# Separating the key and query norm chains in the GDN unit, and moving the first two tiles of the next block's normed input into the unit's step loop

A Trainium2 kernel in raw Bass, reviewed for correctness before it was run.

## The reference

~~~python
import jax, jax.numpy as jnp
from jax import lax
import numpy as np
D_MODEL = 1024
BATCH = 1
SEQ = 2048
DEPTH = 1
CHUNK = 64
RET_HEADS = 4
RET_DK = 128
RET_DV = 128
GDN_HEADS = 4
GDN_DK = 128
GDN_DV = 128
CONV_WIDTH = 4
D_FF = 4 * D_MODEL
ROPE_BASE = 10000.0
NORM_EPS = 1e-6
RET_QK_W = RET_HEADS * RET_DK
RET_W = RET_HEADS * RET_DV
GDN_QK_W = GDN_HEADS * GDN_DK
GDN_W = GDN_HEADS * GDN_DV
MIX_W = RET_W + GDN_W
CONV_CH = 2 * GDN_QK_W + GDN_W
D_IN = 2 * RET_QK_W + 2 * RET_W + 2 * GDN_QK_W + 2 * GDN_W + 2 * GDN_HEADS
N_MOD = 6
kernel_name = "hybrid_retention_gdn_adaln_block"
def rmsnorm(x, w):
    xf = x.astype(jnp.float32)
    y = xf * lax.rsqrt(jnp.mean(xf * xf, axis=-1, keepdims=True) + NORM_EPS)
    return (y * w.astype(jnp.float32)).astype(x.dtype)
def modulate(h, shift, scale):
    return h * (1.0 + scale[:, None, :]) + shift[:, None, :]
def l2norm(x):
    return x * lax.rsqrt(jnp.sum(x * x, axis=-1, keepdims=True) + NORM_EPS)
def rotary(x, positions):
    d = x.shape[-1]
    inv = ROPE_BASE ** (-jnp.arange(0, d, 2, dtype=jnp.float32) / d)
    ang = positions[:, None] * inv[None, :]
    cos = jnp.cos(ang)[None, :, None, :]
    sin = jnp.sin(ang)[None, :, None, :]
    x1, x2 = jnp.split(x, 2, axis=-1)
    return jnp.concatenate([x1 * cos - x2 * sin, x1 * sin + x2 * cos], axis=-1)
def causal_depthwise_conv(x, w):
    ch = x.shape[-1]
    return lax.conv_general_dilated(
        x, w[:, None, :], window_strides=(1,), padding=[(CONV_WIDTH - 1, 0)],
        dimension_numbers=("NWC", "WIO", "NWC"), feature_group_count=ch)
def to_chunks(x):
    b, t, h, d = x.shape
    return x.reshape(b, t // CHUNK, CHUNK, h, d).transpose(0, 3, 1, 2, 4)
def from_chunks(x):
    b, h, n, c, d = x.shape
    return x.transpose(0, 2, 3, 1, 4).reshape(b, n * c, h, d)
def retention_chunkwise(q, k, v):
    n_heads = q.shape[1]
    log_gamma = jnp.log(1.0 - 2.0 ** (-5.0 - jnp.arange(n_heads, dtype=jnp.float32)))
    j = jnp.arange(CHUNK, dtype=jnp.float32)
    intra_decay = jnp.exp(log_gamma[:, None, None] * jnp.abs(j[:, None] - j[None, :]))
    scores = jnp.einsum("bhncd,bhnsd->bhncs", q, k) * intra_decay[None, :, None]
    o_intra = jnp.einsum("bhncs,bhnsv->bhncv", scores, v)
    q_dec = q * jnp.exp(log_gamma[:, None] * (j + 1.0)[None, :])[None, :, None, :, None]
    k_dec = k * jnp.exp(log_gamma[:, None] * (CHUNK - 1.0 - j)[None, :])[None, :, None, :, None]
    chunk_decay = jnp.exp(log_gamma * CHUNK)[None, :, None, None]
    def step(state, xs):
        qd, kd, vc = xs
        o = jnp.einsum("bhcd,bhdv->bhcv", qd, state)
        state = state * chunk_decay + jnp.einsum("bhcd,bhcv->bhdv", kd, vc)
        return state, o
    b, h, _, _, dk = q.shape
    s0 = jnp.zeros((b, h, dk, v.shape[-1]), jnp.float32)
    xs = (jnp.moveaxis(q_dec, 2, 0), jnp.moveaxis(k_dec, 2, 0), jnp.moveaxis(v, 2, 0))
    _, o_cross = lax.scan(step, s0, xs)
    return o_intra + jnp.moveaxis(o_cross, 0, 2)
def gated_delta_rule_chunked(q, k, v, g, beta):
    gc = jnp.cumsum(g, axis=-1)
    idx = jnp.arange(CHUNK)
    tril = idx[:, None] >= idx[None, :]
    strict = idx[:, None] > idx[None, :]
    diff = gc[..., :, None] - gc[..., None, :]
    decay = jnp.exp(jnp.where(tril, diff, -jnp.inf))
    kk = jnp.einsum("bhncd,bhnsd->bhncs", k, k)
    lower = jnp.where(strict, beta[..., :, None] * kk * decay, 0.0)
    eye = jnp.eye(CHUNK, dtype=jnp.float32)
    rhs = jnp.concatenate([beta[..., None] * v, beta[..., None] * k * jnp.exp(gc)[..., None]], axis=-1)
    a_mat = jnp.broadcast_to(eye, lower.shape) + lower
    sol = lax.linalg.triangular_solve(a_mat, rhs, left_side=True, lower=True, unit_diagonal=True)
    dv = v.shape[-1]
    u, w = sol[..., :dv], sol[..., dv:]
    attn = jnp.einsum("bhncd,bhnsd->bhncs", q, k) * decay
    q_g = q * jnp.exp(gc)[..., None]
    g_last = gc[..., -1]
    k_dec = k * jnp.exp(g_last[..., None] - gc)[..., None]
    def step(state, xs):
        qg, at, uc, wc, kd, gl = xs
        v_new = uc - jnp.einsum("bhcd,bhdv->bhcv", wc, state)
        o = jnp.einsum("bhcd,bhdv->bhcv", qg, state) + jnp.einsum("bhcs,bhsv->bhcv", at, v_new)
        state = state * jnp.exp(gl)[:, :, None, None] + jnp.einsum("bhcd,bhcv->bhdv", kd, v_new)
        return state, o
    b, h, _, _, dk = q.shape
    s0 = jnp.zeros((b, h, dk, dv), jnp.float32)
    xs = tuple(jnp.moveaxis(t, 2, 0) for t in (q_g, attn, u, w, k_dec, g_last))
    _, o = lax.scan(step, s0, xs)
    return jnp.moveaxis(o, 0, 2)
def token_mix(proj, positions, conv_w, a_log, dt_bias, ret_norm_w, gdn_norm_w):
    b, t, _ = proj.shape
    sizes = (RET_QK_W, RET_QK_W, RET_W, RET_W, GDN_QK_W, GDN_QK_W, GDN_W, GDN_W, GDN_HEADS, GDN_HEADS)
    cuts = np.cumsum(sizes)[:-1].tolist()
    rq, rk, rv, rg, gq, gk, gv, gz, ga, gb = jnp.split(proj, cuts, axis=-1)
    rq = rotary(rq.reshape(b, t, RET_HEADS, RET_DK), positions)
    rk = rotary(rk.reshape(b, t, RET_HEADS, RET_DK), positions) * (RET_DK ** -0.5)
    rv = rv.reshape(b, t, RET_HEADS, RET_DV)
    ro = from_chunks(retention_chunkwise(to_chunks(rq), to_chunks(rk), to_chunks(rv)))
    mu = jnp.mean(ro, axis=-1, keepdims=True)
    var = jnp.mean(jnp.square(ro - mu), axis=-1, keepdims=True)
    ro = ((ro - mu) * lax.rsqrt(var + NORM_EPS)).reshape(b, t, RET_W) * ret_norm_w
    ret_out = ro * jax.nn.silu(rg)
    qkv = jax.nn.silu(causal_depthwise_conv(jnp.concatenate([gq, gk, gv], axis=-1), conv_w))
    gq, gk, gv = jnp.split(qkv, [GDN_QK_W, 2 * GDN_QK_W], axis=-1)
    gq = l2norm(gq.reshape(b, t, GDN_HEADS, GDN_DK)) * (GDN_DK ** -0.5)
    gk = l2norm(gk.reshape(b, t, GDN_HEADS, GDN_DK))
    gv = gv.reshape(b, t, GDN_HEADS, GDN_DV)
    beta = jax.nn.sigmoid(gb)
    g = -jnp.exp(a_log) * jax.nn.softplus(ga + dt_bias)
    n = t // CHUNK
    g_c = g.reshape(b, n, CHUNK, GDN_HEADS).transpose(0, 3, 1, 2)
    beta_c = beta.reshape(b, n, CHUNK, GDN_HEADS).transpose(0, 3, 1, 2)
    go = from_chunks(gated_delta_rule_chunked(to_chunks(gq), to_chunks(gk), to_chunks(gv), g_c, beta_c))
    go = go * lax.rsqrt(jnp.mean(go * go, axis=-1, keepdims=True) + NORM_EPS) * gdn_norm_w
    gdn_out = go.reshape(b, t, GDN_W) * jax.nn.silu(gz)
    return jnp.concatenate([ret_out, gdn_out], axis=-1)
def setup_inputs(seed: int = 0) -> dict:
    key = jax.random.key(seed)
    ks = jax.random.split(key, 20)
    f32 = jnp.float32
    nrm = lambda k, shape, s: jax.random.normal(k, shape, f32) * s
    dt = jnp.exp(jax.random.uniform(ks[7], (DEPTH, GDN_HEADS), f32, np.log(1e-3), np.log(1e-1)))
    return {
        "x": nrm(ks[0], (BATCH, SEQ, D_MODEL), 1.0),
        "c": nrm(ks[1], (BATCH, D_MODEL), 1.0),
        "ada_w": nrm(ks[2], (DEPTH, D_MODEL, N_MOD * D_MODEL), 0.5 * D_MODEL ** -0.5),
        "ada_b": nrm(ks[3], (DEPTH, N_MOD * D_MODEL), 0.02),
        "norm_mix_w": 1.0 + nrm(ks[4], (DEPTH, D_MODEL), 0.02),
        "w_in": nrm(ks[5], (DEPTH, D_MODEL, D_IN), D_MODEL ** -0.5),
        "conv_w": nrm(ks[6], (DEPTH, CONV_WIDTH, CONV_CH), CONV_WIDTH ** -0.5),
        "a_log": jnp.log(jax.random.uniform(ks[8], (DEPTH, GDN_HEADS), f32, 1.0, 16.0)),
        "dt_bias": dt + jnp.log(-jnp.expm1(-dt)),
        "ret_norm_w": 1.0 + nrm(ks[9], (DEPTH, RET_W), 0.02),
        "gdn_norm_w": 1.0 + nrm(ks[10], (DEPTH, GDN_DV), 0.02),
        "w_out": nrm(ks[11], (DEPTH, MIX_W, D_MODEL), MIX_W ** -0.5),
        "norm_mlp_w": 1.0 + nrm(ks[12], (DEPTH, D_MODEL), 0.02),
        "w_ff1": nrm(ks[13], (DEPTH, D_MODEL, D_FF), D_MODEL ** -0.5),
        "w_ff2": nrm(ks[14], (DEPTH, D_FF, D_MODEL), D_FF ** -0.5),
        "norm_final_w": 1.0 + nrm(ks[15], (D_MODEL,), 0.02),
    }
def reference(x, c, ada_w, ada_b, norm_mix_w, w_in, conv_w, a_log, dt_bias, ret_norm_w,
              gdn_norm_w, w_out, norm_mlp_w, w_ff1, w_ff2, norm_final_w):
    t = x.shape[1]
    positions = jnp.arange(t, dtype=jnp.float32)
    f32 = jnp.float32
    for l in range(DEPTH):
        mod = jax.nn.silu(c) @ ada_w[l] + ada_b[l]
        shift_a, scale_a, gate_a, shift_m, scale_m, gate_m = jnp.split(mod, N_MOD, axis=-1)
        h = modulate(rmsnorm(x, norm_mix_w[l]), shift_a, scale_a)
        proj = (h @ w_in[l]).astype(f32)
        mixed = token_mix(proj, positions, conv_w[l].astype(f32), a_log[l].astype(f32),
                          dt_bias[l].astype(f32), ret_norm_w[l].astype(f32),
                          gdn_norm_w[l].astype(f32)).astype(x.dtype)
        x = x + gate_a[:, None, :] * (mixed @ w_out[l])
        h = modulate(rmsnorm(x, norm_mlp_w[l]), shift_m, scale_m)
        x = x + gate_m[:, None, :] * (jnp.square(jax.nn.relu(h @ w_ff1[l])) @ w_ff2[l])
    return rmsnorm(x, norm_final_w)
_drawn_inputs = setup_inputs
def setup_inputs(seed=0):
    import zlib
    import numpy as np
    out = dict(_drawn_inputs(seed))
    spreads = {}
    factors = {'norm_mix_w': 8.0,
     'a_log': 2.884,
     'ret_norm_w': 28.47,
     'gdn_norm_w': 27.304,
     'norm_mlp_w': 21.592,
     'norm_final_w': 7.884}
    for name, (base, spread) in spreads.items():
        noise = np.random.default_rng([zlib.crc32(name.encode()), seed]).standard_normal(out[name].shape)
        drawn = base * np.exp(spread * noise) if base else spread * noise
        out[name] = __import__('jax').numpy.asarray(drawn.astype(out[name].dtype))
    for name, factor in factors.items():
        out[name] = (out[name] * factor).astype(out[name].dtype)
    return out
~~~

## The kernel before

This version passed the check below.

Parts that the change does not touch are left out, as marked.

~~~python
from contextlib import ExitStack
import numpy as np
import concourse.bass as bass
from concourse import mybir
ACT = mybir.ActivationFunctionType
ALU = mybir.AluOpType
AX = mybir.AxisListType
F32 = mybir.dt.float32
F32R = mybir.dt.float32r
P = 128
D = 1024
SEQ = 2048
NT = 512
NB = SEQ // NT
KT = D // P
HEADS = 4
SUB = NT // P
CHUNK = 64
FF = 4 * D
EPS = 1e-6
DK = 128
TAPS = 4
HIST = TAPS - 1
UNIT = 8
GK, GQ, GV, RK, RQ, RV, RG, GZ = range(UNIT)
FFG = 4
NG = FF // P // FFG
TILES_PER_BLOCK = HEADS * UNIT + KT + NG * 2 * FFG
NRAW = 2
HALVES = 4
LEVELS = 7
PAR_MASK = 32
PAR = PAR_MASK + P
(C_RETW, C_GDNW, C_QDEC, C_KDEC, C_SDEC) = range(12, 17)
SEMAPHORES = """
const_in lmask_in cs_in par_in mod_par_in host_consts
raw0 raw1 w_hi w_lo w_used
ada0 ada1 ada2 ada3 silu_c ada_sums mod_cols mod_ready
sq_ready sq_added colsum_ready ms_ready rstd_ready diag_ready row_ready row_kept xn_ready
hf_ready h_hi h_lo
t_turned u_turned
wg_split gate_rows gate_copied gate_out gate_steps gate_exp
proj_evac out_evac ff1_relu ff1_evac hid_hi hid_lo ff2_evac
unit_start front_start conv_steps tanh_k tanh_q tanh_v tanh_rg tanh_gz y_k y_q y_v y_rg y_gz
swap_k swap_q rot_cos_k rot_sin_k rot_cos_q rot_sin_q rot_k rot_q
gstrict d_out gc_out d_exp gc_exp d_mask beta_d
rt_out kdec_r v_r s_out s_masked r_upd r_cross r_state
gt_out sqk_ready sqq_ready ss_steps nk_ready k_nat kt_out kt_ready v_nat
kk_out attn_ready lt_ready lvl_mask u_first t_first_out t_ready x_out x_ready y_out t_next u_next
negc_ready gfac gvar rvar sr_kept silu_v mod_steps gates_done kd_ready ks_out r_ready tr_out vnew_ready upd_out g_state o2_out
ro_steps rsq rpow ro_t go_steps gsq gpow go_t
mix_r mix_g state_kept
o_ready o_dma0 o_dma1 o_dma2 o_dma3 x1_in
""".split()
def build(nc, xT, w_all, w_gate, ada_w, c_col, ada_b, norms, par, masks, cos, sin, gate_par, out):
    ctx = ExitStack()
    with ctx:
        def sb(name, shape, dt=F32):
            return ctx.enter_context(nc.sbuf_tensor(name, shape, dt))
        S = {n: ctx.enter_context(nc.semaphore(n)) for n in SEMAPHORES}
        hT = sb("hT", [P, 2, KT, NT], F32R)
        mT = sb("mT", [P, 2, KT, NT], F32R)
# ... lines 63 to 65 left out
        hidden_ctx = nc.sbuf_tensor("hid", [P, 2, 2, FFG, NT], F32R)
        hid = hidden_ctx.__enter__()
        hidden_ctx.__exit__(None, None, None)
        mixing = sb("mixing", [P, 16, NT])
        (yk, sqk, sqq, gs, LT, orr, th, swp,
         yq, yv, knat, kT, vnat, Dm, attn, og) = (mixing[:, i, :] for i in range(16))
        T, U, X, Lm, bD = yk, yv, sqk, sqq, gs
        conv_at = {GK: yk, GQ: LT, GV: orr}
        tanh_at = {GK: th, GQ: sqk, GV: sqq}
        pg = sb("pg", [P, 3, HIST + NT])
        pr = sb("pr", [P, 5, NT])
# ... lines 77 to 79 left out
        io = sb("io", [P, 4, NT])
        row1 = sb("row1", [P, NT])
        cs = sb("cs", [P, 2, NT])
        consts = sb("consts", [P, 4, P])
# ... lines 84 to 90 left out
        Sr = sb("Sr", [P, P])[:, :]
        Sg = sb("Sg", [P, P])[:, :]
        hist = sb("hist", [P, HEADS, 3 * HIST])
        rv_ = sb("rvv", [P, 2, P])
        small = sb("small", [P, 256])
        ab = sb("ab", [P, 48 + 7 * KT + 8 + 48])
        wg = sb("wg", [P, KT, 8])
        wgs = sb("wgs", [P, 2, KT, 8], F32R)
        ident, ones, upper, strict = (consts[:, i, :] for i in range(4))
        mod = ab[:, 0:48]
        A1, B1, GA, A2, B2, GM, WF = (ab[:, 48 + i * KT:48 + (i + 1) * KT] for i in range(7))
        ccol = ab[:, 104:112]
        adab = ab[:, 112:160]
        nrm = small[:, 0:24]
        gpar = small[:, 24:32]
        mhalf = small[:, 240:248]
        ms, rstd = small[:, 36:40], small[:, 40:44]
        negA = small[:, 44:48]
        eg = small[:, 48:60]
        negc = small[:, 60:64]
        ssk, ssq, nk, nq = (small[:, 64 + 4 * i:68 + 4 * i] for i in range(4))
        ss, nkq = small[:, 64:72], small[:, 72:80]
        rme, rva, rrs = (small[:, 80 + 4 * i:84 + 4 * i] for i in range(3))
        gva, grs, gfa, gtm = (small[:, 92 + 4 * i:96 + 4 * i] for i in range(4))
        gx, gu, gz_, gp, gq_ = (small[:, 112 + 16 * i:128 + 16 * i] for i in range(5))
        gbt = small[:, 192:208]
        scol = small[:, 208:216]
        stmp = small[:, 216:224]
        acc = ctx.enter_context(nc.psum_tensor("acc", [P, 2, 512], F32))
        pm = ctx.enter_context(nc.psum_tensor("pm", [P, 6, 512], F32))
        bA, bB, bC, bD_, bE, bF = (pm[:, i, :] for i in range(6))
        block = ctx.enter_context(nc.Block())
        def sub(ap, t):
            return ap[:, t * P:(t + 1) * P]
        def by_sub(ap):
            return ap.rearrange("p (t c) -> p t c", t=SUB)
        def over_tokens(col4):
            return col4.unsqueeze(2).to_broadcast([P, SUB, P])
        def over_subs(m):
            return m.unsqueeze(1).to_broadcast([P, SUB, P])
        sqrow, dg = row1[:, :], io[:, 2, :]
        gateT = io[:, 3, :]
        def tile_of(b, phase_tile):
# ... lines 134 to 142 left out
        LEAD = KT
        def norm_no(b, which):
            return 1 + 3 * b + which
        RAWSEM = (S["raw0"], S["raw1"])
        ADASEM = (S["ada0"], S["ada1"], S["ada2"], S["ada3"])
        ada_at = [k % 4 for k in range(KT)] + [k % 3 for k in range(2 * KT)]
        ada_turn = [ada_at[:k].count(ada_at[k]) for k in range(3 * KT)]
        OSEM = (S["o_dma0"], S["o_dma1"], S["o_dma2"], S["o_dma3"])
        GSTEPS = 19
# ... lines 152 to 201 left out
        def _(e):
# ... lines 203 to 242 left out
            def project(q, pt, s, hn=None):
                i, k = s // KT, s % KT
                if k == 0:
                    e.wait_ge(S["proj_evac"], pt + i - 1)
                if hn is not None and i == 0:
                    e.wait_ge(S["h_lo"], KT * hn + k + 1)
                step(q + i // 4, i % 4, k // 4, k % 4, hT[:, :, k, :], acc[:, i % 2, :], k == 0, k == KT - 1)
            def mix(b, u, n, s):
                if s == 8:
                    e.wait_ge(S["row_kept"], 2 * b)
                    e.wait_ge(S["gstrict"], n + 1)
                    e.wait_ge(S["unit_start"], 4 * n + 1)
# ... lines 255 to 293 left out
                if s == 17:
                    e.wait_ge(S["kt_ready"], n + 1)
                    e.wait_ge(S["v_nat"], n + 1)
                    e.wait_ge(S["sqq_ready"], n + 1)
                    four(bB, kT, kT)
                    four(bF, kT, yq).then_inc(S["kk_out"], 1)
# ... lines 300 to 302 left out
                if 22 <= s <= 42 and s % 4 == 2:
# ... lines 304 to 307 left out
                    else:
                        e.wait_ge(S["t_next"], (LEVELS - 2) * n + l - 1)
                        turn(bF, T).then_inc(S["t_turned"], 1)
                    four(bE, Lm, T).then_inc(S["x_out"], 1)
                if 24 <= s <= 44 and s % 4 == 0:
                    l = (s - 24) // 4 + 1
                    e.wait_ge(S["x_ready"], (LEVELS - 1) * n + l)
                    if l > 1:
                        e.wait_ge(S["u_turned"], (LEVELS - 2) * n + l - 1)
                    else:
                        e.wait_ge(S["attn_ready"], n + 1)
# ... lines 319 to 358 left out
            def lead(q, pt):
                for s in range(LEAD):
                    project(q, pt, s)
            def unit(b, u, n, q, pt, first=LEAD, hn=None, norm=False):
                for s in range(first, UNIT * KT):
                    if q is not None:
# ... lines 365 to 393 left out
            def block_of_tokens(b, last):
# ... lines 395 to 398 left out
                n, q = b * HEADS + HEADS - 1, quarter_of(b, (HEADS - 1) * UNIT)
                unit(b, HEADS - 2, n - 1, quarter_of(b, (HEADS - 2) * UNIT), proj_of(b, HEADS - 2), norm=not last)
                turned_out(n - 1)
                if last:
                    unit(b, HEADS - 1, n, None, None)
                else:
                    e.wait_ge(S["row_kept"], 2 * b + 1)
                    unit(b, HEADS - 1, n, q, proj_of(b, HEADS - 1), first=0, hn=1 + 2 * b)
                e.wait_ge(S["mix_r"], 3 * HEADS * (b + 1))
# ... lines 408 to 419 left out
                for j in range(1, KT):
                    if j >= 2:
                        e.wait_ge(S["out_evac"], KT * b + j - 1)
                    for k in range(KT):
                        out_step(b, last, j, k)
                stats(norm_no(b, 1) - last)
                def ff1(q, g, par, after):
                    for i in range(FFG):
# ... lines 428 to 433 left out
                        for k in range(KT):
                            if after == "out" and i == 0:
                                e.wait_ge(S["h_lo"], KT * (2 + 2 * b - last) + k + 1)
                            step(q, i, k // 4, k % 4, mT[:, :, k, :], acc[:, i % 2, :], k == 0, k == KT - 1)
# ... lines 438 to 456 left out
                if not last:
                    e.wait_ge(S["ff2_evac"], 2 * NG * FFG * (b + 1) - 1)
                    lead(quarter_of(b + 1, 0), proj_of(b + 1, 0))
                stats(norm_no(b, 2) - last)
            with e.Fori(0, NB - 1) as b:
                block_of_tokens(b, False)
            block_of_tokens(NB - 1, True)
        @block.scalar
        def _(e):
# ... lines 466 to 480 left out
            def modulated(hn, dst, A, B, used, count, tiles=range(KT)):
                e.wait_ge(used, count)
                for j in tiles:
# ... lines 484 to 489 left out
                    e.activation(dst[:, 0, j, :], io[:, 2 + j % 2, :], ACT.Copy).then_inc(S["h_hi"], 1)
            def next_h(b, tiles, halves_left):
                modulated(1 + 2 * b, hT, A1, B1, S["w_used"], 8 * quarter_of(b, (HEADS - 1) * UNIT) - halves_left, tiles)
            def gate_exps(m):
# ... lines 494 to 534 left out
            def unit(b, n, q, pt, next_front=True, norm=False):
                for s in range(UNIT * KT):
                    if s % 4 == 0 and q is not None:
                        hi(q, s // 4 + 3)
                    if s % 8 == 0 and s and q is not None:
                        evac(n, q, s // 8 - 1)
                    if s == 8:
# ... lines 542 to 550 left out
                    if s == 12:
                        e.wait_ge(S["gt_out"], n + 1)
                        e.activation(sqk, bE, ACT.Square).then_inc(S["sqk_ready"], 1)
                        e.activation(sqq, bF, ACT.Square).then_inc(S["sqq_ready"], 1)
                        e.activation(vnat, bB, ACT.Copy, scale=0.5).then_inc(S["v_nat"], 1)
                    if s == 14:
# ... lines 557 to 561 left out
                    if s == 20:
                        e.wait_ge(S["t_first_out"], n + 1)
                        e.activation(T, bE, ACT.Copy).then_inc(S["t_ready"], 1)
                    if 22 <= s <= 42 and s % 4 == 2:
                        l = (s - 22) // 4 + 1
                        if l > 1:
                            e.wait_ge(S["y_out"], (LEVELS - 1) * n + l - 1)
                            e.wait_ge(S["t_turned"], (LEVELS - 2) * n + l - 1)
                            e.activation(U, bF, ACT.Copy).then_inc(S["u_turned"], 1)
                        e.wait_ge(S["x_out"], (LEVELS - 1) * n + l)
                        e.activation(X, bE, ACT.Copy).then_inc(S["x_ready"], 1)
                    if s == 31:
                        e.wait_ge(S["ro_steps"], 6 * n + 4)
                        e.activation(th, orr, ACT.Square).then_inc(S["rsq"], 1)
                    if s in range(47, 63, 4):
                        t = (s - 47) // 4
                        e.wait_ge(S["tr_out"], SUB * n + t + 1)
                        if t:
                            e.wait_ge(S["o2_out"], SUB * n + t)
                        e.activation(rv_[:, 1, :], sub(bE, t), ACT.Copy,
                                     scale=cgb[:, SUB + t:SUB + t + 1]).then_inc(S["vnew_ready"], 1)
                    if next_front:
                        front(n + 1, pt + UNIT, s)
                    if norm and 10 <= s < 10 + 3 * KT and (s - 10) % 3 == 0:
                        if s == 10:
                            e.wait_ge(S["x1_in"], 32 + 32 * b)
                            io_written(b)
                        square(norm_no(b, 0), (s - 10) // 3)
                if norm:
                    next_h(b, (0, 1), 1)
                if q is not None:
                    evac(n, q, UNIT - 1)
                e.wait_ge(S["go_steps"], 6 * n + 2)
                e.activation(Dm, og, ACT.Square).then_inc(S["gsq"], 1)
            e.wait_ge(S["mod_par_in"], 64)
            e.activation(scol, ccol, ACT.Exp, scale=-1.0).then_inc(S["silu_c"], 1)
            e.activation(negA, gpar[:, 0:4], ACT.Exp).then_inc(S["silu_c"], 1)
            e.wait_ge(S["const_in"], 32)
            e.activation(wgs[:, 0, :, :], wg[:, :, :], ACT.Copy).then_inc(S["wg_split"], 1)
            for h in range(3):
                hi(0, h)
            e.wait_ge(S["x1_in"], 16)
            e.wait_ge(S["mod_cols"], 1)
            for j in range(KT):
                square(0, j)
            modulated(0, hT, A1, B1, S["mod_ready"], 1)
            for i in range(UNIT):
                hi(0, 2 * i + 3)
                hi(0, 2 * i + 4)
                evac(None, 0, i)
                if i == 0:
# ... lines 613 to 615 left out
            def block_of_tokens(b, last):
# ... lines 617 to 620 left out
                n, q = b * HEADS + HEADS - 1, quarter_of(b, (HEADS - 1) * UNIT)
                unit(b, n - 1, quarter_of(b, (HEADS - 2) * UNIT), proj_of(b, HEADS - 2), norm=not last)
                if last:
                    io_written(b)
                    unit(b, n, None, None, next_front=False)
                else:
                    next_h(b, range(2, KT), 0)
                    e.wait_ge(S["xn_ready"], KT * (2 + 2 * b))
                    e.dma_start(x1[:, :, :], xT[b]).then_inc(S["x1_in"], 16)
# ... lines 630 to 634 left out
                for j in range(KT):
                    hi(out_quarter(b, last), 2 * j + 3)
                    if j:
                        e.wait_ge(S["out_evac"], KT * b + j)
                        square(norm_no(b, 1) - last, j - 1)
                    hi(out_quarter(b, last), 2 * j + 4)
                e.wait_ge(S["out_evac"], KT * (b + 1))
                square(norm_no(b, 1) - last, KT - 1)
                modulated(2 + 2 * b - last, mT, A2, B2, S["w_used"], 8 * (out_quarter(b, last) + KT // 4))
                def ff1(q, g, par):
# ... lines 645 to 670 left out
                for o in range(KT):
                    hi(ffq + 2 * NG - 1, o + 3)
                    if o:
                        e.wait_ge(S["ff2_evac"], 2 * NG * FFG * (b + 1) - KT + o)
                        square(norm_no(b, 2) - last, o - 1)
                    if not last:
                        for s in range(36 + 3 * o, 39 + 3 * o):
                            front((b + 1) * HEADS, proj_of(b + 1, 0), s)
                e.wait_ge(S["ff2_evac"], 2 * NG * FFG * (b + 1))
                square(norm_no(b, 2) - last, KT - 1)
                for j in range(KT):
                    e.wait_ge(S["o_ready"], KT * b + j + 1)
# ... lines 683 to 689 left out
        def _(e):
            one = 1.0
            def scaled_sums(n, bank):
                e.wait_ge(S["colsum_ready"], n + 1)
                e.tensor_scalar(ms, bank[:, 0:2 * SUB:2], 1.0 / D, EPS, ALU.mult, ALU.add).then_inc(S["ms_ready"], 1)
            def diagonal(n):
                e.wait_ge(S["rstd_ready"], n + 1)
                e.tensor_tensor(by_sub(dg), over_subs(ident), over_tokens(rstd), ALU.mult).then_inc(S["diag_ready"], 1)
            def row_of(n):
                scaled_sums(n, bB)
                diagonal(n)
                e.wait_ge(S["row_ready"], n + 1)
            def add_square(n, j):
# ... lines 703 to 705 left out
                e.tensor_tensor(sqrow, sqrow, io[:, j % 2, :], ALU.add).then_inc(S["sq_added"], 1)
            def normed(n, hn, row, tiles=range(KT)):
                e.wait_ge(S["sq_added"], (KT - 1) * (n + 1))
                for j in tiles:
# ... lines 710 to 815 left out
                e.tensor_tensor(swp, swp, cs[:, 1, :], ALU.mult).then_inc(sin_, 1)
                e.wait_ge(sin_, n + 1)
                e.wait_ge(cos_, n + 1)
                e.tensor_tensor(rot[:, i, :], rot[:, i, :], swp, ALU.add).then_inc(done, 1)
            def mixed(n, sem, bank, w, gate, y, dst):
                e.scalar_tensor_tensor(out=y, in0=bank, scalar=w, in1=gate, op0=ALU.mult, op1=ALU.mult).then_inc(sem, 1)
                e.wait_ge(sem, 3 * n + 1)
                e.tensor_scalar(dst(0), y, one, None, ALU.mult).then_inc(sem, 1)
                e.wait_ge(sem, 3 * n + 2)
                e.tensor_tensor(dst(1), y, dst(0).bitcast(F32), ALU.subtract).then_inc(sem, 1)
            def next_norm(b, s):
                n = norm_no(b, 0)
                if s >= 15 and s % 3 == 0 and s < 15 + 3 * (KT - 1):
                    add_square(n, (s - 12) // 3)
                if s == 40:
                    scaled_sums(n, bC)
                if s == 42:
                    diagonal(n)
                if s == 44:
                    e.wait_ge(S["row_ready"], n + 1)
                    e.tensor_copy(row1[:, :], bC).then_inc(S["row_kept"], 1)
            def unit(b, u, n, pt=None, norm=False):
                for s in range(UNIT * KT):
                    if s == 8:
                        e.wait_ge(S["gc_exp"], n + 1)
                        e.tensor_scalar(negc, eg[:, 0:4], -1.0, None, ALU.mult).then_inc(S["negc_ready"], 1)
                    if s == 12:
                        e.wait_ge(S["sqk_ready"], n + 1)
                        e.tensor_reduce(ssk, by_sub(sqk), AX.X, ALU.add).then_inc(S["ss_steps"], 1)
                        e.wait_ge(S["sqq_ready"], n + 1)
                        e.tensor_reduce(ssq, by_sub(sqq), AX.X, ALU.add).then_inc(S["ss_steps"], 1)
                        e.wait_ge(S["ss_steps"], 3 * n + 2)
                        e.tensor_scalar(ss, ss, 4 * EPS, None, ALU.add).then_inc(S["ss_steps"], 1)
                    if s == 13:
                        e.wait_ge(S["nk_ready"], n + 1)
                        e.tensor_tensor(by_sub(knat), by_sub(bE), over_tokens(nk), ALU.mult).then_inc(S["k_nat"], 1)
                        e.wait_ge(S["s_out"], n + 1)
                        e.tensor_tensor(by_sub(rs[:, 2, :]), by_sub(bA), over_subs(cur[:, PAR_MASK:PAR]),
                                        ALU.mult).then_inc(S["s_masked"], 1)
                    if s == 14:
                        twice_silu(S["tanh_rg"], n, gts[:, 0, :], gts[:, 0, :], pr[:, RG - RK, :], S["y_rg"])
                        twice_silu(S["tanh_gz"], n, gts[:, 1, :], gts[:, 1, :], pr[:, GZ - RK, :], S["y_gz"])
                    if s == 17:
                        e.wait_ge(S["kk_out"], n + 1)
                        e.wait_ge(S["beta_d"], n + 1)
                        e.tensor_tensor(LT, bB, bD, ALU.mult).then_inc(S["lt_ready"], 1)
                    if s in (16, 20, 24):
                        t = (s - 16) // 4
                        e.wait_ge(S["r_cross"], SUB * n + t + 1)
                        e.wait_ge(S["r_upd"], n + 1)
                        if t:
                            e.wait_ge(S["r_state"], 3 * n + t)
                        e.scalar_tensor_tensor(out=Sr[:, :], in0=Sr[:, :], scalar=cur[:, C_SDEC:C_SDEC + 1],
                                               in1=sub(bA, t), op0=ALU.mult, op1=ALU.add).then_inc(S["r_state"], 1)
                    if s == 18:
                        e.wait_ge(S["lvl_mask"], LEVELS * n + 1)
                        e.tensor_tensor(by_sub(U), over_subs(ident), by_sub(Lm), ALU.subtract).then_inc(S["u_first"], 1)
                        e.tensor_tensor(attn, bF, Dm, ALU.mult).then_inc(S["attn_ready"], 1)
                    if 24 <= s <= 44 and s % 4 == 0:
                        l = (s - 24) // 4 + 1
                        e.wait_ge(S["y_out"], (LEVELS - 1) * n + l)
# ... lines 877 to 882 left out
                        else:
                            e.wait_ge(S["u_turned"], (LEVELS - 2) * (n + 1))
                            e.tensor_tensor(U, U, bF, ALU.subtract).then_inc(S["u_next"], 1)
                    if s == 28:
# ... lines 887 to 893 left out
                        e.wait_ge(S["ro_steps"], 6 * n + 2)
                        e.tensor_reduce(rme, by_sub(orr), AX.X, ALU.add).then_inc(S["ro_steps"], 1)
                        e.wait_ge(S["ro_steps"], 6 * n + 3)
                        e.scalar_tensor_tensor(out=by_sub(orr), in0=over_tokens(rme), scalar=-1.0 / P, in1=by_sub(orr),
                                               op0=ALU.mult, op1=ALU.add).then_inc(S["ro_steps"], 1)
                        e.wait_ge(S["state_kept"], 2 * n + 1)
                        e.tensor_scalar(states[:, 0, u, :], Sr[:, :], one, None, ALU.mult).then_inc(S["sr_kept"], 1)
                    if s == 32:
                        e.wait_ge(S["rsq"], n + 1)
                        e.tensor_reduce(rva, by_sub(th), AX.X, ALU.add).then_inc(S["rvar"], 1)
                        e.wait_ge(S["rvar"], n + 1)
                        e.tensor_scalar(rva, rva, 4.0 / P, 4 * EPS, ALU.mult, ALU.add).then_inc(S["ro_steps"], 1)
                    if s == 34:
                        e.wait_ge(S["rpow"], n + 1)
                        e.tensor_tensor(by_sub(orr), by_sub(orr), over_tokens(rrs), ALU.mult).then_inc(S["ro_steps"], 1)
                    if s == 37:
                        e.wait_ge(S["ro_t"], n + 1)
                        e.wait_ge(S["w_used"], 8 * quarter_of(b, 0))
                        mixed(n, S["mix_r"], bC, cur[:, C_RETW:C_RETW + 1], gts[:, 0, :], orr, lambda h: mT[:, h, u, :])
                    if s in range(46, 62, 4):
                        t = (s - 46) // 4
                        e.wait_ge(S["ks_out"], SUB * n + t + 1)
                        if t == 0:
                            e.wait_ge(S["negc_ready"], n + 1)
                        else:
                            e.wait_ge(S["tr_out"], SUB * n + t)
                        e.scalar_tensor_tensor(out=rv_[:, 0, :], in0=sub(bB, t), scalar=negc[:, t:t + 1],
                                               in1=sub(vnat, t), op0=ALU.mult, op1=ALU.add).then_inc(S["r_ready"], 1)
                    if s in range(49, 65, 4):
                        t = (s - 49) // 4
                        e.wait_ge(S["upd_out"], SUB * n + t + 1)
                        if t:
                            e.wait_ge(S["g_state"], SUB * n + t)
                        e.scalar_tensor_tensor(out=Sg[:, :], in0=Sg[:, :], scalar=eg[:, 8 + t:9 + t],
                                               in1=sub(bD_, t), op0=ALU.mult, op1=ALU.add).then_inc(S["g_state"], 1)
                    if pt is not None:
                        front(b, u + 1, n + 1, pt + UNIT, s)
                    if norm:
                        next_norm(b, s)
                if norm:
                    e.wait_ge(S["row_kept"], 2 * b + 1)
                    normed(norm_no(b, 0), 1 + 2 * b, row1[:, :], (0, 1))
                e.wait_ge(S["o2_out"], SUB * n + SUB)
                e.tensor_tensor(by_sub(og), by_sub(bF), over_tokens(eg[:, 0:4]), ALU.mult).then_inc(S["go_steps"], 1)
                e.wait_ge(S["go_steps"], 6 * n + 1)
                e.tensor_tensor(og, og, bA, ALU.add).then_inc(S["go_steps"], 1)
                e.tensor_tensor(gtm, nq, nq, ALU.mult).then_inc(S["gfac"], 1)
                e.wait_ge(S["g_state"], SUB * n + SUB)
                e.tensor_scalar(states[:, 1, u, :], Sg[:, :], one, None, ALU.mult).then_inc(S["state_kept"], 1)
                e.wait_ge(S["gsq"], n + 1)
                e.tensor_reduce(gva, by_sub(Dm), AX.X, ALU.add).then_inc(S["go_steps"], 1)
                e.wait_ge(S["gfac"], n + 1)
                e.wait_ge(S["go_steps"], 6 * n + 3)
                e.tensor_tensor(gtm, gtm, gva, ALU.mult).then_inc(S["go_steps"], 1)
                e.wait_ge(S["go_steps"], 6 * n + 4)
                e.tensor_scalar(gtm, gtm, 4.0 / (P * DK), 4 * EPS, ALU.mult, ALU.add).then_inc(S["gvar"], 1)
                e.wait_ge(S["gpow"], n + 1)
                e.scalar_tensor_tensor(out=gfa, in0=nq, scalar=float(DK) ** -0.5, in1=grs, op0=ALU.mult,
                                       op1=ALU.mult).then_inc(S["go_steps"], 1)
                e.wait_ge(S["go_steps"], 6 * n + 5)
                e.tensor_tensor(by_sub(og), by_sub(og), over_tokens(gfa), ALU.mult).then_inc(S["go_steps"], 1)
                if pt is not None:
                    start_early(b, u + 1, n + 1)
                e.wait_ge(S["go_t"], n + 1)
                mixed(n, S["mix_g"], bE, cur[:, C_GDNW:C_GDNW + 1], gts[:, 1, :], og, lambda h: mT[:, h, HEADS + u, :])
            e.memset(mhalf, -0.5).then_inc(S["host_consts"], 1)
            e.memset(states[:, :, :, :], 0.0).then_inc(S["host_consts"], 1)
            e.memset(hist[:, :, :], 0.0).then_inc(S["host_consts"], 1)
# ... lines 962 to 996 left out
            row_of(0)
            normed(0, 0, bA)
            e.wait_ge(S["xn_ready"], KT)
            gates(0)
# ... lines 1001 to 1016 left out
            def block_of_tokens(b, last):
# ... lines 1018 to 1020 left out
                n = b * HEADS + HEADS - 1
                unit(b, HEADS - 2, n - 1, proj_of(b, HEADS - 2), norm=not last)
                if not last:
                    normed(norm_no(b, 0), 1 + 2 * b, row1[:, :], range(2, KT))
                start_late(HEADS - 1, n)
                unit(b, HEADS - 1, n)
# ... lines 1027 to 1029 left out
                for j in range(KT):
# ... lines 1031 to 1033 left out
                    if j >= 2:
                        add_square(norm_no(b, 1) - last, j - 1)
                add_square(norm_no(b, 1) - last, KT - 1)
                row_of(norm_no(b, 1) - last)
                normed(norm_no(b, 1) - last, 2 + 2 * b - last, bA)
                def ff1(g):
                    for i in range(FFG):
# ... lines 1041 to 1045 left out
                def ff2(q, g, squares=False):
                    for o in range(2 * FFG):
# ... lines 1048 to 1050 left out
                        e.scalar_tensor_tensor(out=x1[:, o, :], in0=acc[:, o % 2, :], scalar=GM[:, o:o + 1],
                                               in1=x1[:, o, :], op0=ALU.mult, op1=ALU.add).then_inc(S["ff2_evac"], 1)
                        if squares and o >= 2:
                            add_square(norm_no(b, 2) - last, o - 1)
                        if squares and not last:
                            for s in range(36 + 3 * o, 39 + 3 * o):
                                front(b + 1, 0, (b + 1) * HEADS, proj_of(b + 1, 0), s)
# ... lines 1058 to 1067 left out
                ff2(ffq + 2 * NG - 1, NG - 1, squares=True)
                add_square(norm_no(b, 2) - last, KT - 1)
                if not last:
                    start_early(b + 1, 0, (b + 1) * HEADS)
                    start_late(0, (b + 1) * HEADS)
                row_of(norm_no(b, 2) - last)
                e.tensor_copy(row1[:, :], bA).then_inc(S["row_kept"], 1)
                e.wait_ge(S["row_kept"], 2 * b + (1 if last else 2))
                for j in range(KT):
                    if j >= 4:
                        e.wait_ge(OSEM[j % 4], 16 * (2 * b + 1))
                    e.scalar_tensor_tensor(out=io[:, j % 4, :], in0=x1[:, j, :], scalar=WF[:, j:j + 1], in1=row1[:, :],
                                           op0=ALU.mult, op1=ALU.mult).then_inc(S["o_ready"], 1)
            with e.Fori(0, NB - 1) as b:
# ... lines 1082 to 1084 left out
        def _(e):
# ... lines 1086 to 1090 left out
            def rms_power(n):
                e.wait_ge(S["ms_ready"], n + 1)
                e.tensor_tensor(rstd, ms, mhalf[:, 0:4], ALU.pow).then_inc(S["rstd_ready"], 1)
            def low_parts(hn, dst, tiles=range(KT)):
                for j in tiles:
# ... lines 1096 to 1098 left out
            def front(b, u, m, pt, s):
# ... lines 1100 to 1106 left out
                    e.tensor_tensor(rot[:, 1, :], pr[:, 1, :], cs[:, 0, :], ALU.mult).then_inc(S["rot_cos_q"], 1)
                if s == 45:
                    e.wait_ge(S["gates_done"], b + 1)
                    e.wait_ge(S["lt_ready"], m)
                    e.tensor_tensor(by_sub(gs), over_subs(strict), over_tokens(gb[:, u, 0:SUB]), ALU.mult).then_inc(S["gstrict"], 1)
            def fronts(b, u, m, pt):
                for s in range(UNIT * KT):
                    front(b, u, m, pt, s)
            def unit(b, n, q, u=None, pt=None, norm=False):
                for s in range(UNIT * KT):
                    if s % 4 == 0 and q is not None:
                        lo(q, s // 4 + 3)
                    if s == 41 and norm:
                        rms_power(norm_no(b, 0))
                    if s == 9:
                        e.wait_ge(S["d_exp"], n + 1)
                        e.tensor_tensor(by_sub(Dm), by_sub(Dm), over_subs(upper), ALU.mult).then_inc(S["d_mask"], 1)
                    if s == 11:
                        e.wait_ge(S["d_mask"], n + 1)
                        e.tensor_tensor(by_sub(bD), by_sub(Dm), over_tokens(cgb[:, SUB:2 * SUB]), ALU.mult).then_inc(S["beta_d"], 1)
                    if s == 12:
                        e.wait_ge(S["ss_steps"], 3 * n + 3)
                        e.tensor_tensor(nkq, ss, mhalf, ALU.pow).then_inc(S["nk_ready"], 1)
                    if s == 17:
                        e.wait_ge(S["lt_ready"], n + 1)
                        e.tensor_tensor(by_sub(Lm), by_sub(LT), over_subs(lmask[:, 0, :]), ALU.mult).then_inc(S["lvl_mask"], 1)
                    if 18 <= s <= 38 and s % 4 == 2:
                        l = (s - 18) // 4 + 1
                        if l == 1:
                            e.wait_ge(S["u_first"], n + 1)
                        else:
                            e.wait_ge(S["x_out"], (LEVELS - 1) * n + l - 1)
                        e.tensor_tensor(by_sub(Lm), by_sub(LT), over_subs(lmask[:, l, :]), ALU.mult).then_inc(S["lvl_mask"], 1)
                    if s == 33:
                        e.wait_ge(S["ro_steps"], 6 * n + 5)
                        e.tensor_tensor(rrs, rva, mhalf[:, 0:4], ALU.pow).then_inc(S["rpow"], 1)
                    if s == 41:
                        e.wait_ge(S["kt_out"], n + 1)
                        e.wait_ge(S["gc_exp"], n + 1)
                        e.tensor_tensor(by_sub(knat), by_sub(knat), over_tokens(eg[:, 4:8]), ALU.mult).then_inc(S["kd_ready"], 1)
                    if pt is not None:
                        front(b, u, n + 1, pt + UNIT, s)
                if norm:
                    low_parts(1 + 2 * b, hT, (0, 1))
                e.wait_ge(S["gvar"], n + 1)
                e.tensor_tensor(grs, gtm, mhalf[:, 0:4], ALU.pow).then_inc(S["gpow"], 1)
            e.wait_ge(S["const_in"], 32)
            e.wait_ge(S["lmask_in"], 16)
# ... lines 1155 to 1164 left out
            def block_of_tokens(b, last):
                with e.Fori(0, HEADS - 2) as u:
                    unit(b, b * HEADS + u, quarter_of(b, 0) + u * (UNIT // 4), u + 1, proj_of(b, u))
                n, q = b * HEADS + HEADS - 1, quarter_of(b, (HEADS - 1) * UNIT)
                unit(b, n - 1, quarter_of(b, (HEADS - 2) * UNIT), HEADS - 1, proj_of(b, HEADS - 2), norm=not last)
                if not last:
                    low_parts(1 + 2 * b, hT, range(2, KT))
                unit(b, n, None if last else q)
                for j in range(2 * KT):
                    lo(out_quarter(b, last), j + 3)
                rms_power(norm_no(b, 1) - last)
                low_parts(2 + 2 * b - last, mT)
                def ff1(q, g, par):
# ... lines 1178 to 1195 left out
                for o in range(2 * FFG):
                    lo(ffq + 2 * NG - 1, o + 3)
                    if not last:
                        if o == 0:
                            e.wait_ge(S["w_used"], 8 * (ffq + 2 * NG - 1))
                        for s in range(36 + 3 * o, 39 + 3 * o):
                            front(b + 1, 0, (b + 1) * HEADS, proj_of(b + 1, 0), s)
                rms_power(norm_no(b, 2) - last)
            with e.Fori(0, NB - 1) as b:
                block_of_tokens(b, False)
# ... lines 1206 to 1285 left out
def kernel(**inputs):
# ... lines 1287 to 1291 left out
    for name, a in laid.items():
        a = np.ascontiguousarray(a)
        arrays[f"in_{name}"] = a
        args.append(nc.dram_tensor(f"in_{name}", a.shape, mybir.dt.from_np(a.dtype), kind="ExternalInput").ap())
    out = nc.dram_tensor("out_0", (NB, P, KT, NT), F32, kind="ExternalOutput").ap()
# ... lines 1297 to 1301 left out
~~~

## The change

The key norm lies on the critical path to `knat` and its transpose, while the query norm is needed only for the final output scale. The joint eight-column sum and power are therefore split: the key is reduced, offset and raised first, and the query follows behind `k_nat` with its own semaphore, `nq_ready`. Separately, tiles 0 and 1 of the next block's normalized and modulated `hT` are produced at steps 59 and 61 of the head `HEADS - 2` unit instead of after its loop. That work then overlaps the last state updates.

~~~diff
--- before.py
+++ after.py
@@ -37,9 +37,9 @@
 raw0 raw1 w_hi w_lo w_used
 ada0 ada1 ada2 ada3 silu_c ada_sums mod_cols mod_ready
 sq_ready sq_added colsum_ready ms_ready rstd_ready diag_ready row_ready row_kept xn_ready
 hf_ready h_hi h_lo
-t_turned u_turned
+t_turned u_turned nq_ready
 wg_split gate_rows gate_copied gate_out gate_steps gate_exp
 proj_evac out_evac ff1_relu ff1_evac hid_hi hid_lo ff2_evac
 unit_start front_start conv_steps tanh_k tanh_q tanh_v tanh_rg tanh_gz y_k y_q y_v y_rg y_gz
 swap_k swap_q rot_cos_k rot_sin_k rot_cos_q rot_sin_q rot_k rot_q
@@ -108,9 +108,8 @@
         negA = small[:, 44:48]
         eg = small[:, 48:60]
         negc = small[:, 60:64]
         ssk, ssq, nk, nq = (small[:, 64 + 4 * i:68 + 4 * i] for i in range(4))
-        ss, nkq = small[:, 64:72], small[:, 72:80]
         rme, rva, rrs = (small[:, 80 + 4 * i:84 + 4 * i] for i in range(3))
         gva, grs, gfa, gtm = (small[:, 92 + 4 * i:96 + 4 * i] for i in range(4))
         gx, gu, gz_, gp, gq_ = (small[:, 112 + 16 * i:128 + 16 * i] for i in range(5))
         gbt = small[:, 192:208]
@@ -586,10 +585,10 @@
                         if s == 10:
                             e.wait_ge(S["x1_in"], 32 + 32 * b)
                             io_written(b)
                         square(norm_no(b, 0), (s - 10) // 3)
-                if norm:
-                    next_h(b, (0, 1), 1)
+                    if norm and s == 61:
+                        next_h(b, (0, 1), 1)
                 if q is not None:
                     evac(n, q, UNIT - 1)
                 e.wait_ge(S["go_steps"], 6 * n + 2)
                 e.activation(Dm, og, ACT.Square).then_inc(S["gsq"], 1)
@@ -833,23 +832,28 @@
                     diagonal(n)
                 if s == 44:
                     e.wait_ge(S["row_ready"], n + 1)
                     e.tensor_copy(row1[:, :], bC).then_inc(S["row_kept"], 1)
+                if s == 59:
+                    e.wait_ge(S["row_kept"], 2 * b + 1)
+                    normed(n, 1 + 2 * b, row1[:, :], (0, 1))
             def unit(b, u, n, pt=None, norm=False):
                 for s in range(UNIT * KT):
                     if s == 8:
                         e.wait_ge(S["gc_exp"], n + 1)
                         e.tensor_scalar(negc, eg[:, 0:4], -1.0, None, ALU.mult).then_inc(S["negc_ready"], 1)
                     if s == 12:
                         e.wait_ge(S["sqk_ready"], n + 1)
                         e.tensor_reduce(ssk, by_sub(sqk), AX.X, ALU.add).then_inc(S["ss_steps"], 1)
-                        e.wait_ge(S["sqq_ready"], n + 1)
-                        e.tensor_reduce(ssq, by_sub(sqq), AX.X, ALU.add).then_inc(S["ss_steps"], 1)
-                        e.wait_ge(S["ss_steps"], 3 * n + 2)
-                        e.tensor_scalar(ss, ss, 4 * EPS, None, ALU.add).then_inc(S["ss_steps"], 1)
+                        e.wait_ge(S["ss_steps"], 4 * n + 1)
+                        e.tensor_scalar(ssk, ssk, 4 * EPS, None, ALU.add).then_inc(S["ss_steps"], 1)
                     if s == 13:
                         e.wait_ge(S["nk_ready"], n + 1)
                         e.tensor_tensor(by_sub(knat), by_sub(bE), over_tokens(nk), ALU.mult).then_inc(S["k_nat"], 1)
+                        e.wait_ge(S["sqq_ready"], n + 1)
+                        e.tensor_reduce(ssq, by_sub(sqq), AX.X, ALU.add).then_inc(S["ss_steps"], 1)
+                        e.wait_ge(S["ss_steps"], 4 * n + 3)
+                        e.tensor_scalar(ssq, ssq, 4 * EPS, None, ALU.add).then_inc(S["ss_steps"], 1)
                         e.wait_ge(S["s_out"], n + 1)
                         e.tensor_tensor(by_sub(rs[:, 2, :]), by_sub(bA), over_subs(cur[:, PAR_MASK:PAR]),
                                         ALU.mult).then_inc(S["s_masked"], 1)
                     if s == 14:
@@ -929,15 +933,13 @@
                     if pt is not None:
                         front(b, u + 1, n + 1, pt + UNIT, s)
                     if norm:
                         next_norm(b, s)
-                if norm:
-                    e.wait_ge(S["row_kept"], 2 * b + 1)
-                    normed(norm_no(b, 0), 1 + 2 * b, row1[:, :], (0, 1))
                 e.wait_ge(S["o2_out"], SUB * n + SUB)
                 e.tensor_tensor(by_sub(og), by_sub(bF), over_tokens(eg[:, 0:4]), ALU.mult).then_inc(S["go_steps"], 1)
                 e.wait_ge(S["go_steps"], 6 * n + 1)
                 e.tensor_tensor(og, og, bA, ALU.add).then_inc(S["go_steps"], 1)
+                e.wait_ge(S["nq_ready"], n + 1)
                 e.tensor_tensor(gtm, nq, nq, ALU.mult).then_inc(S["gfac"], 1)
                 e.wait_ge(S["g_state"], SUB * n + SUB)
                 e.tensor_scalar(states[:, 1, u, :], Sg[:, :], one, None, ALU.mult).then_inc(S["state_kept"], 1)
                 e.wait_ge(S["gsq"], n + 1)
@@ -1124,10 +1126,13 @@
                     if s == 11:
                         e.wait_ge(S["d_mask"], n + 1)
                         e.tensor_tensor(by_sub(bD), by_sub(Dm), over_tokens(cgb[:, SUB:2 * SUB]), ALU.mult).then_inc(S["beta_d"], 1)
                     if s == 12:
-                        e.wait_ge(S["ss_steps"], 3 * n + 3)
-                        e.tensor_tensor(nkq, ss, mhalf, ALU.pow).then_inc(S["nk_ready"], 1)
+                        e.wait_ge(S["ss_steps"], 4 * n + 2)
+                        e.tensor_tensor(nk, ssk, mhalf[:, 0:4], ALU.pow).then_inc(S["nk_ready"], 1)
+                    if s == 14:
+                        e.wait_ge(S["ss_steps"], 4 * n + 4)
+                        e.tensor_tensor(nq, ssq, mhalf[:, 0:4], ALU.pow).then_inc(S["nq_ready"], 1)
                     if s == 17:
                         e.wait_ge(S["lt_ready"], n + 1)
                         e.tensor_tensor(by_sub(Lm), by_sub(LT), over_subs(lmask[:, 0, :]), ALU.mult).then_inc(S["lvl_mask"], 1)
                     if 18 <= s <= 38 and s % 4 == 2:
~~~

## The check

The check is the build for the chip, then a run in the instruction-level simulator with its race detector on. The run must end, and the outputs must be finite and agree with the reference within bounds. The ways it can end:

A. it passes
B. a data race: two accesses to the same memory (SBUF, PSUM or DRAM) that nothing orders, a PSUM bank conflict among them
C. a semaphore race: a wait that different increments can meet, or an increment or clear that is not ordered with a wait and can change what the wait sees
D. deadlock or hang: instructions wait on each other for ever, whether the build finds the cycle, the simulator stops, or the run times out
E. NaN or inf turns up in an output or on the way
F. wrong values: finite, but they differ from the reference by more than the check allows
G. a read of memory that was never written or still holds another tile's data, or an access out of bounds
H. the build refuses the kernel: no space, an operand or instruction that the hardware rules do not allow, or a check of the builder such as low-precision accumulation
I. the chip stops the program with an error

## The review, before the run

**`ss_steps` counts.** Each unit now makes four increments, all on the vector engine: ssk reduce (4n+1), ssk offset (4n+2), ssq reduce (4n+3), ssq offset (4n+4).
- The vector engine waits 4n+1 and 4n+3 before its in-place offsets, so both same-engine read-after-writes are guarded. The Trainium skill's VectorE page says program order alone does not make those safe.
- Pool waits `4 * n + 2` and `4 * n + 4`.
- Increment 4n+3 is issued only after `nk_ready >= n + 1`, so Pool's first wait has passed by then.
- Increment 4n+5 comes after the vector engine's `nq_ready >= n + 1`, late in unit n, so Pool's second wait has passed too. No wait can be met by a foreign increment.

**Small columns.** `ssk`, `ssq`, `nk` and `nq` are 64:68, 68:72, 72:76 and 76:80, which are disjoint. The pow operands are `[P, 4]` against `mhalf[:, 0:4]`.
- `ssk` of unit n+1 overwrites what Pool read before `nk_ready`. `ssq` likewise follows `nq_ready`.
- `nq` has two visible readers, `gtm` and `gfa`. Both follow the new `e.wait_ge(S["nq_ready"], n + 1)`.
- Both readers are completed through the `gfac` and `go_steps` waits before the next unit's `ss_steps` lets Pool rewrite `nq`.
- `nk` is read by `knat` only after `nk_ready`.

**`sqq` reuse.** `Lm` is the same memory as `sqq`, and the `sqq` reduce has moved later. Pool's first `Lm` write waits `lt_ready`. The vector engine issues that at s=17, after its own wait on 4n+3, so the reduce has completed. `X` is `sqk`; it is written at s=22, behind the x_out chain.

**Lost transitive order.** This place deserves the least trust. `k_nat` used to imply `sqq_ready`; it no longer does, so PE may transpose `knat` while ACT still reads bF or bB.
- A transpose into either bank would be a collision; per the skill's PSUM page, any two engines on one bank and quadrant collide.
- The transpose's bank is in lines not shown.
- The first visible writes to bB and bF after the squares are at s=17, behind explicit `v_nat` and `sqq_ready` waits. Those waits would be misplaced if the transpose already used either bank. bE is released by `sqk_ready` and `k_nat`, so the likely target is safe.
- The vector engine reading bE while ACT reads bF or bB touches different banks.

**Deadlock, norm split.** Vector s=13 needs Pool s=12, which needs vector s=12. Pool s=14 needs vector s=13, which needs ACT's second square at s=12. The chain only runs forward.

**Early `normed` at s=59.**
- The square additions run at s=15 to 33, seven of them, which satisfies `(KT - 1) * (n + 1)`.
- `row1` is written at s=44 and `row_kept` is waited on.
- Behind it, `modulated` overwrites `dg` (`io[:, 2, :]`) for tile 0. Its PE read ended at `row_ready`, which is waited on at s=44.
- For tile 1 it uses `io[:, 3, :]`. Visible gate and output-DMA users are finished: `io_written` precedes the squares.

**Early `next_h` at s=61.**
- The `w_used` bound is unchanged at 8Q-1, so only the last half (k=4..7) of the last projection is outstanding. `hT` tiles 0 and 1 are free.
- PE reaches that count at project step 59. It needs weight halves issued by s=56 or earlier, and ACT issues even its s=60 half before blocking.
- The last recurrence trip is r_ready at 58, vnew at ACT 59, upd near PE 60, g_state at vector 61. ACT's vnew precedes its new wait, and vector 59 does not need ACT 61. No cycle.
- `evac(n, q, UNIT - 1)` still follows `next_h`, as before. Pool's `low_parts` stays after the loop and waits on the same counts.

**Resources and numerics.** One semaphore is added, for about 137 of the 256 on the core, of which some are reserved. The arithmetic per element is the same: sum, plus 4·EPS, power -0.5. No new memory is read before it is written.

**Residual.** A hidden use of `ss`, `nkq` or an old `3 * n` count in the lines not shown would break it. Nothing visible suggests one.

A 0.87, B 0.05, C 0.02, D 0.03, E 0.005, F 0.01, G 0.005, H 0.01, I 0.00

Forecast: A

## The result

The version passed the check.

## Which parts matter

Each of these was run through the same check:

- the change without its part at lines 837 to 837 (from `def unit(b, u, n, pt=None, norm=False):`) of the kernel before: deadlocked ("DeadlockException: Deadlock detected! / simulate(): machine quiescent with 17 timeline(s) still parked — deadlock: /   core 0 I-10495: parked on SemWait { wait: SyncWait { sync_type: semaphore, id: 225, ant_name: Some("gsq"), wait_mode: sem_ge_reg, wait_value: None, wait_reg: Some("DVE_tmp_10176") }, receive_overhead_ns: 7 }")

## Why

**Key chain.** `ss_steps` now takes four increments per unit, all from the vector engine.
- Step 12 gives 4n+1 (key reduce) and 4n+2 (key offset). Step 13 gives 4n+3 (query reduce) and 4n+4 (query offset).
- Each in-place offset waits for its reduce: `4 * n + 1` and `4 * n + 3`.
- Pool's `e.wait_ge(S["ss_steps"], 4 * n + 2)` needs only step 12, so it can raise `nk_ready` before the vector engine reaches step 13's `nk_ready` wait.

A stale count would have mattered here. With `3 * n + 3` kept, at n = 0 Pool would wait for 3 while the semaphore stood at 2. In code order the third increment follows the vector engine's `nk_ready` wait, and `nk_ready` follows Pool's wait, so they would close a cycle (not run).

**Query chain.** Pool reads `ssq` after `4 * n + 4` and raises `nq_ready`. The vector engine waits `nq_ready` just before `gtm`, and `gfa` comes later. Before the change `nk_ready` covered both norms; now it covers only the key. No run leaves out the `nq_ready` wait. Pool's later `lvl_mask` increments reach the vector engine before `gtm`, and nothing shown says whether they would have been enough.

**Reuse of `sqq`.** `Lm` is the same memory. The later query reduce is complete before the offset's `4 * n + 3` wait ends. `lt_ready` comes after that, at step 17, and Pool's first `Lm` write waits for `lt_ready`.

**Moved norm tiles.** The part left out in the run is the insertion just before `def unit(b, u, n, pt=None, norm=False):`, which is the `s == 59` block. The old call after the loop was still removed, so nothing normalized tiles 0 and 1. That run deadlocked, with a vector wait on `gsq` parked (its register is `DVE_tmp_10176`).

Code order for that run:
- ACT: `next_h(b, (0, 1), 1)` at step 61, then the rest of the loop, then `evac`, then `e.activation(Dm, og, ACT.Square).then_inc(S["gsq"], 1)`.
- Vector: the loop, then `e.wait_ge(S["gsq"], n + 1)`, then the end of `unit`, and only after that `normed(..., range(2, KT))`.

The waiter is the vector engine on `gsq`; the holder is ACT's Square, which stands behind `next_h`. The likely stop for ACT is inside `modulated`, waiting for a normalized tile. The only remaining `normed` call for this hidden state lies behind the vector engine's own `gsq` wait.

In the passing version `normed` stands at vector step 59, ahead of that wait. At that point `row_kept` comes from step 44, and the seven square additions come from steps 15 to 33. ACT's last `vnew_ready` is at step 59, before its new blocking point at 61, so the new wait does not hold back the `vnew_ready` that the last state update needs.

**Not settled.** The message prints one of 17 parked timelines, so ACT's stop is inferred, and the wait inside `modulated` is in lines left out. The bank of the `knat` transpose is also left out. `k_nat` no longer implies that the query square is finished; the pass shows that the race detector found no conflict there, but not by which line. No timing is shown, so any gain from the change is open.

## On a chip

The pass covers the simulator's ordering and race model, not the chip's timing. The skill's PSUM page says that different engines touching one bank and quadrant together raise an error and can corrupt data; since `k_nat` no longer waits for the query square, the `knat` transpose is one place to look on a chip. No chip run is shown.

## The review in hindsight

The forecast was right. What decided it was following the `ss_steps` counts engine by engine ("The chain only runs forward") and placing ACT's last `vnew_ready` at step 59, ahead of the new wait at 61 ("No cycle").

One gap is real. The check of the moved `normed` and `next_h` covered the buffers, the weight halves, the state recurrence and the place of `evac` and `low_parts`, but not the `gsq` wait in the unit's tail. There the vector engine waits for `gsq`, and ACT raises `gsq` only after `next_h`. So the first two tiles must be normalized ahead of that wait, and that is where the run with a part left out stopped. The shipped order satisfies this, so the verdict stands.

The least-trusted place, the lost `sqq_ready` order behind the transpose, was answered partly by "the likely target is safe", a guess that the review admitted. The pass agrees with it but does not show which line makes it so.

## What to carry to other kernels

When a producer and its consumer on two engines are moved together, check the new positions against the later waits between the same engines. Here tiles 0 and 1 had to be normalized before the vector engine's `gsq` wait, because ACT raises `gsq` only after consuming them; with the producer missing, the run deadlocked with that wait parked. When one joint semaphore step is split in two, recount every wait on the semaphore and list what the old signal used to imply for other readers.
